# A change to a kernel

A Trainium2 kernel in raw Bass. Each change is traced through the code before it is run; then its result is given, and at the end why.

## The inputs

From the reference program:

~~~python
D_MODEL = 1024
BATCH = 1
SEQ = 512
DEPTH = 1
CHUNK = 64
Q_BLOCK = 128
NORM_EPS = 1e-6
MASK_VALUE = -1e30
TINY = 1e-30
MIX_WIDTH = D_MODEL
HGRN_HEADS = 4
HGRN_WIDTH = MIX_WIDTH // 4
HGRN_KEY_DIM = HGRN_WIDTH // HGRN_HEADS
HGRN_VAL_DIM = HGRN_WIDTH // HGRN_HEADS
POOL_WINDOWS = (2, 4, 8, 16)
POOL_GROUPS = len(POOL_WINDOWS)
POOL_WIDTH = MIX_WIDTH // 4
POOL_GROUP_DIM = POOL_WIDTH // POOL_GROUPS
FOX_HEADS = 8
FOX_WIDTH = MIX_WIDTH // 2
FOX_HEAD_DIM = FOX_WIDTH // FOX_HEADS
IN_WIDTHS = (HGRN_WIDTH, HGRN_WIDTH, HGRN_WIDTH, HGRN_WIDTH,
             POOL_WIDTH, POOL_WIDTH,
             FOX_WIDTH, FOX_WIDTH, FOX_WIDTH, FOX_WIDTH, FOX_HEADS)
IN_WIDTH = int(sum(IN_WIDTHS))
IN_SPLIT_POINTS = tuple(int(v) for v in np.cumsum(IN_WIDTHS)[:-1])
RWKV_HEAD = 64
RWKV_HEADS = D_MODEL // RWKV_HEAD
RWKV_DIM = RWKV_HEADS * RWKV_HEAD
DECAY_LORA = 64
ICLR_LORA = 64
GATE_LORA = 160
GN_EPS = 64e-5
RWKV_COLS = sum(RWKV_SPLIT)
NSA_HEAD = 64
CONV_W = 3
def setup_inputs(seed=0):
    out = dict(first_inputs(seed))
    for name, value in second_inputs(seed + 1).items():
        if name != "x":
            out[name + "_2"] = value
    return out
def setup_inputs(seed=0):
    import zlib
    import numpy as np
    out = dict(_drawn_inputs(seed))
    spreads = {}
    factors = {'rwkv_a0_2': 2.791, 'rwkv_ln_b_2': 4.801, 'cmp_pos_k_2': 8.0, 'ffn_conv_b_2': 4.124}
    for name, (base, spread) in spreads.items():
        noise = np.random.default_rng([zlib.crc32(name.encode()), seed]).standard_normal(out[name].shape)
        drawn = base * np.exp(spread * noise) if base else spread * noise
        out[name] = __import__('jax').numpy.asarray(drawn.astype(out[name].dtype))
    for name, factor in factors.items():
        out[name] = (out[name] * factor).astype(out[name].dtype)
    return out
~~~

## The kernel

This version passes the check below. Parts that the changes do not touch are left out, as marked.

~~~python
import concourse.bass as bass
from concourse import mybir
from contextlib import ExitStack
FP32 = mybir.dt.float32
FP32R = mybir.dt.float32r
ALU = mybir.AluOpType
ACT = mybir.ActivationFunctionType
AX = mybir.AxisListType
P = 128
T = 512
TT = T // P
D = 1024
KT = D // P
DH = 64
# ... lines 15 to 45 left out
N_PCOLS = _pack([("pre_norm", KT), ("mix_pre", KT), ("ffn_pre", KT), ("hgrn_norm", 2), ("pool_scale", 2),
# ... lines 47 to 56 left out
def build_program(nc, d, x_saved, fc_saved, out):
    with ExitStack() as ctx:
        sems = {}
        def sem(name):
            if name not in sems:
                sems[name] = ctx.enter_context(nc.semaphore(name))
            return sems[name]
# ... lines 64 to 66 left out
        par = tensor("par", N_PCOLS)
        stat = tensor("stat", 256)
        start = (nc.sbuf_base + 31) // 32 * 32
        tensor("memory", MEMORY)
# ... lines 71 to 99 left out
        def over(ap, n):
            return ap.unsqueeze(1).broadcast_to([P, n, ap.shape[1]])
        def along(ap, n):
            return ap.unsqueeze(2).broadcast_to([P, ap.shape[1], n])
        def across(col):
            return col.broadcast_to([P, DH])
        ident, head_ones = cst("ident"), cst("head_ones")
# ... lines 107 to 159 left out
        m_gram, m_low, m_blk = view(at, 256), view(at + 256, DH), view(at + 320, DH)
        m_e, m_one = view(at + 384, 2, DH), view(at + 512, DH)
        m_reset = view(at + 576, T)
        at += 1088
        a_r = view(at, 2, TT, 2, P)
        b_h, k_h = view(at + 2048, 2, T), view(at + 3072, 2, T)
        at += 4096
        v_tok, b_tok, k_tok = (view(at + 1024 * n, TT, 256) for n in range(3))
# ... lines 168 to 170 left out
        gram = view(at, TT, 4, 256)
        pw_even, invt, inv, mid = (view(at + 4096 + 1024 * n, TT, 4, DH) for n in range(4))
        pw_odd, pwt = inv, mid
        m_all, s_all, s_part = (view(at + 4096 + 1024 * n, 2, 2, TT, DH) for n in (0, 2, 3))
        s_all = s_all.rearrange("p a b c v -> p (a b c v)").rearrange("p (m n v) -> p m n v", n=2, v=DH)
        ba, br, ka, kr = (gram[:, :, :, n * DH:(n + 1) * DH] for n in range(4))
        r_q, k_q, v_q, lw_q, b_q, pm_q, pi_q, pp_q, av_q, kk_q, t1_q, t2_q = (
            view(1024 * n if n < 4 else at + 1024 * (n - 4), 2, T) for n in range(12))
        x_a, w_a = view(0, TT, 4, P), view(2048, TT, 4, P)
        e_m = [view(2048 + 1024 * m, TT, 4, DH) for m in range(2)]
# ... lines 181 to 184 left out
        v_mid, y_q = (view(1024 * n, TT, 256, of=extra) for n in range(2))
        low = view(2048, TT, 4, DH, of=extra)
        v_by_head = v_mid.rearrange("p c (h v) -> p c h v", v=DH)
        g_q, t3_q = (b_h.rearrange("p n t -> p (n t)"), k_h.rearrange("p n t -> p (n t)"))
        g_q, t3_q = (x.rearrange("p (c x) -> p c x", c=TT) for x in (g_q, t3_q))
# ... lines 190 to 242 left out
        base = {}
# ... lines 244 to 298 left out
        J = {}
        def job(*key):
            J[key] = total[0]
            total[0] += 1
        def twice(q, *kinds):
            for kind in kinds:
                for n in range(2):
                    job(q, kind, n)
        for q in range(4):
# ... lines 308 to 310 left out
            job(q, "k", 1)
            job(q, "r", 0)
            job(q, "ss")
            job(q, "r", 1)
            twice(q, "kk")
            job(q, "v", 0)
            if q:
                twice(q - 1, "out")
            job(q, "v", 1)
            twice(q, "tb", "tk", "low")
            for c in range(TT):
                for x in range(2):
# ... lines 323 to 349 stand in the diff
            twice(q, "s")
            if q < 3:
                job(q + 1, "k", 0)
            twice(q, "y")
            job(q, "st")
        jobs("kcvc", 4)
        twice(3, "out")
        for n in range(8):
            job("q", n)
            for key in ((), ("hidden", 0), ("hidden", 1), ("blocks", 0), ("blocks", 1), ("gates", 0), ("gates", 1), ())[n:n + 1]:
                if key:
                    job(*key)
# ... lines 362 to 381 left out
        def ra(q, kind, n=0):
            return J[q, kind, n]
# ... lines 384 to 390 left out
        def ps(j):
            return bank[bank_use(j)[0]][:, :]
        def wait_full(eng, j):
            b, n = bank_use(j)
            eng.wait_ge(full[b], n + 1)
        def wait_read(eng, j):
            b, n = bank_use(j)
            eng.wait_ge(free[b], n + 1)
        def claim(pe, j):
            b, n = bank_use(j)
            if n:
                pe.wait_ge(free[b], n)
            elif b >= FEW_BANKS:
                pe.wait_ge(sem("hg_taken"), b - FEW_BANKS + 1)
# ... lines 405 to 430 left out
        def tokens(job, w, a, width, rows=D, by_tile=False):
# ... lines 432 to 434 left out
            while k < rows // P:
                nk = min(2 * per_piece, rows // P - k)
                src = w[k * P:(k + nk) * P, a:a + width].rearrange("(k p) c -> p k c", p=P)
# ... lines 438 to 454 left out
        for name, at_ in (("f", 256), ("q", 0), ("ga", 768), ("gb", 1280)):
            first_pair(name, 0, at_)
        tokens(base["p1", "i"], w1, 512, 256)
        for name, at_, pairs in (("gc", 3072, 2), ("u", 1024, 1), ("qc", 1536, 2), ("kc", 2048, 2)):
# ... lines 459 to 510 left out
        def phase_loads(act, name, pairs):
            for dst, src in pairs:
                act.dma_start(dst, src).then_inc(sem("loaded_" + name), 16)
# ... lines 514 to 530 left out
        L_LN = [plan_loads("ln", [(ln_q[:, 0, :], d["g_ln_w"][:, 256 * q:256 * q + 256]),
# ... lines 532 to 586 left out
        def _(sp):
            for i in range(TT):
                sp.dma_start(x_tok[:, i, :], d["x"][i * P:(i + 1) * P, :]).then_inc(x_in[i], 16)
            def load(name, pairs):
                for dst, src in pairs:
                    sp.dma_start(dst, src).then_inc(sem("loaded_" + name), 16)
            for n, loads in enumerate(uses):
# ... lines 594 to 618 left out
                for dst, src in loads:
                    sp.dma_start(dst, src).then_inc(w_loaded[n % RAW_SLOTS], 16)
            for i in range(TT):
                for hf in range(2) if i == TT - 1 else (None,):
                    part = slice(0, D) if hf is None else slice(512 * hf, 512 * hf + 512)
                    sp.wait_ge(sem("result_ready"), i + 1 + (hf or 0))
                    sp.dma_start(out[i * P:(i + 1) * P, part], x_tok[:, i, part]).then_inc(sem("result_out"), 16)
            sp.wait_ge(sem("result_out"), 16 * (TT + 1))
        @block.tensor
        def _(pe):
            def mm(o, w, x, first=True, last=True):
                return pe.matmul(o, w, x, start=first, stop=last)
            def fill(j, ins):
                ins.then_inc(full[bank_use(j)[0]], 1)
            def transposes(j, tiles, width=P):
                claim(pe, j)
                for i, t in enumerate(tiles):
                    ins = pe.transpose(ps(j)[:, i * P:(i + 1) * P], t, ident)
                fill(j, ins)
# ... lines 638 to 647 left out
            def to_channels(j, x, turned=None):
                w = take_piece()
                claim(pe, j)
                for k in range(KT):
                    if turned:
                        wait_read(pe, base[turned] + k)
# ... lines 654 to 656 left out
            def to_tokens(j0, x, width, ready=None, by_tile=False):
                k0, kt = 0, x[0].shape[1]
                while k0 < kt:
                    w = [take_piece()]
                    nk = w[0][0].shape[1]
                    two = by_tile and k0 + 2 * nk == kt
# ... lines 663 to 692 left out
            def attend(name, between=()):
                order = base[name]
                done, quads, quad, probs, pt = ATT[name]
                def scores(s, b):
                    w = (tile_of(s) + 1) * P
                    at_ = b * w if shared(s) else 0
# ... lines 699 to 753 left out
            def level_products(i):
# ... lines 755 to 760 left out
                if LEVELS[i] != 64:
# ... lines 762 to 764 left out
                    for c in range(TT):
                        for n in range(2):
                            at_ = (2 * c + n) * DH
                            for x in range(2):
                                half = slice(x * DH, x * DH + DH)
                                for z in range(2):
                                    tok = slice(c * P + z * DH, c * P + z * DH + DH)
# ... lines 772 to 775 left out
                for pair in range(2):
# ... lines 777 to 779 left out
                    for m in range(4):
                        c, n = 2 * pair + m // 2, m % 2
                        for x in range(2):
                            half = slice(x * DH, x * DH + DH)
                            tok = slice(c * P, (c + 1) * P)
# ... lines 785 to 815 left out
            for n in range(2):
                for c in range(TT):
                    tok = slice(c * P, (c + 1) * P)
# ... lines 819 to 831 left out
            def spread(j, scale, n):
                claim(pe, j)
                for c in range(TT):
                    for x in range(2):
                        at_ = 4 * c + 2 * n + x
# ... lines 837 to 859 left out
            for n in range(3):
                to_channels(base["lora"] + n, h_both, None if n else "n2")
            to_channels(J[0, "k", 0], h_both)
            have(pe, "rwkv")
# ... lines 864 to 885 stand in the diff
                    transposes(J[q, "out", n], [y_q[:, c, n * P:(n + 1) * P] for c in range(TT)])
            def some_channels(j, w, ks):
                for k in ks:
                    ins = mm3(ps(j), [v[:, k, :] for v in w], [v[:, k, :] for v in h_both], k == 0, k == KT - 1)
                return ins
            for q in range(4):
                for kind, half in (("decay", slice(0, 64)), ("a", slice(64, 128))):
                    for n in range(2):
                        j = J[q, kind, n]
                        c0 = (2 * q + n) * P
                        claim(pe, j)
                        fill(j, mm(ps(j), lora_w[half, c0:c0 + P], lo_wa[half, :]))
# ... lines 898 to 908 left out
                fill(J[q, "v", 0], some_channels(J[q, "v", 0], w_v, range(3, KT)))
# ... lines 910 to 913 left out
                for kind, src in (("tb", b_h), ("tk", k_h)):
                    for n in range(2):
                        transposes(J[q, kind, n], [src[:, n, i * P:(i + 1) * P] for i in range(TT)])
                pe.wait_ge(sem("operands_ready"), 2 * (q + 1))
                for x in range(2):
                    claim(pe, J[q, "low", x])
                for c in range(TT):
# ... lines 921 to 929 stand in the diff
                    for x in range(2):
                        claim(pe, J[q, "gram", c, x])
                    for n in range(2):
                        for m, src in enumerate((b_h, k_h)):
# ... lines 934 to 990 stand in the diff
                        tok = slice((2 * g + c) * P, (2 * g + c + 1) * P)
# ... lines 992 to 1021 stand in the diff
                                for z in range(2):
                                    j = J[q, "e", g, z]
                                    for x in range(2):
                                        h = 2 * n + x
                                        ins = mm(ps(j)[both[x], at_:at_ + DH], w_a[both[z], c, h, DH:P],
                                                 b_tok[both[z], c, h * DH:(h + 1) * DH] if m else br[both[z], c, h, :])
                                    if c == 2 * g + 1 and m == 1 and n == 1:
                                        fill(j, ins)
                for z in range(2):
                    claim(pe, J[q, "s", z])
                for c in range(TT):
                    for n in range(2):
                        at_ = P * 2 * n + DH * c
# ... lines 1035 to 1106 left out
            def hidden(m):
# ... lines 1108 to 1110 left out
                for n in range(2):
                    wait_read(pe, base["kcvc"] + 2 * m + n)
# ... lines 1113 to 1205 left out
        def _(act):
# ... lines 1207 to 1212 left out
            def run(o, i, f, **kw):
                return act.activation(o, i, f, **kw)
            def read(j, ins):
                ins.then_inc(free[bank_use(j)[0]], 1)
            def copy_out(j, o, scale=1.0, width=512, parts=slice(0, P)):
                wait_full(act, j)
                read(j, run(o, ps(j)[parts, 0:width], ACT.Copy, scale=scale))
            next_piece = [0]
            def stream_more():
# ... lines 1222 to 1227 left out
                run(hi, raw, ACT.Copy).then_inc(w_hi, 1)
            def stream_to(j, ahead=1):
                while next_piece[0] < min(piece_of[j] + 1 + ahead, len(pieces)):
                    stream_more()
            def hi_of(name, o, i):
                run(o, i, ACT.Copy).then_inc(sem(name + "_hi"), 1)
            def norm_hi(n, gain):
                for k in range(KT):
                    j = base["n%d" % (n + 1)] + k
                    wait_full(act, j)
                    run(h_hi[:, k, :], ps(j), ACT.Copy, scale=params(gain, k)).then_inc(sem("h_hi"), 1)
# ... lines 1239 to 1285 left out
            run(ident_r, ident, ACT.Copy).then_inc(sem("mask_ready"), 1)
# ... lines 1287 to 1293 left out
            for name in P1:
                j = base["p1", name]
                stream_to(j)
                kind, n = name.rstrip("0123456789"), int(name[-1]) if name[-1].isdigit() else 0
# ... lines 1298 to 1346 left out
            for c in range(2):
                act.wait_ge(sem("hg_summed"), c + 1)
                run(hg_o[:, c, :], bank[6 + c][:, :], ACT.Copy).then_inc(sem("hg_taken"), 1)
# ... lines 1350 to 1396 left out
            def to_mix(j, rest):
# ... lines 1398 to 1403 left out
                run(z_pad[:, m % 2, 1:513], ps(j), ACT.Copy)
                read(j, run(z_c[:, m % 2, :], ps(j), ACT.Copy, scale=rest))
            act.wait_ge(sem("rest_ready"), 1)
            for n in range(3):
                to_mix(base["lora"] + n, mu_rest[:, 24 + n:25 + n])
            act.wait_ge(sem("mixed"), 3)
# ... lines 1410 to 1420 stand in the diff
            def y_out(q):
                o = y_q.rearrange("p c (n x v) -> p c n x v", n=2, x=2)
                halves_ = (slice(0, DH), slice(DH, P))
                for x in range(2):
                    j = J[q, "y", x]
                    wait_full(act, j)
                    src = ps(j).rearrange("p (c n v) -> p c n v", c=TT, n=2)
                    if x == 0:
                        ins = run(o[:, :, :, x, :], src, ACT.Copy)
                    else:
                        for z in range(2):
                            ins = run(o[halves_[z], :, :, x, :], src[halves_[1 - z]], ACT.Copy)
# ... lines 1433 to 1439 left out
            for q in range(4):
# ... lines 1441 to 1455 left out
                run(pm_q, b_q, ACT.Exp, bias=stat[:, 32:33], scale=LOG_DECAY).then_inc(sem("decays_ready"), 1)
# ... lines 1457 to 1469 left out
                    act.wait_ge(sem("gates_ready"), q)
                for kind, dst in (("tb", b_tok), ("tk", k_tok), ("tv", v_tok)):
                    for n in range(2):
                        j = J[q, kind, n]
# ... lines 1474 to 1500 stand in the diff
                    stream_to(J[q + 1, "k", 1])
                for x in range(2):
                    wait_read(act, J[q, "y", x])
                run(sq_q, y_q, ACT.Square).then_inc(sem("gn_squared"), 1)
            act.wait_ge(sem("gates_ready"), 4)
            root("gn", 3, stat[:, 56:72], stat[:, 56:72])
            for m, dst in enumerate((xk, xv)):
                for n in range(2):
                    j = base["kcvc"] + 2 * m + n
# ... lines 1510 to 1638 left out
        def _(pool):
            pool_step = sem("pool_step")
            steps = [0]
            def after(ins):
                ins.then_inc(pool_step, 1)
                steps[0] += 1
                pool.wait_ge(pool_step, steps[0])
# ... lines 1646 to 1653 left out
            for c in range(2):
# ... lines 1655 to 1660 left out
                else:
# ... lines 1662 to 1664 left out
                    after(pool.tensor_copy(b[up, 16:528], a[up, 16:528]))
                after(pool.tensor_tensor(b[:, 16:528], b[:, 16:528], inv_count[:, c, :], ALU.mult))
# ... lines 1667 to 1670 left out
            def scale_output(q):
                pool.wait_ge(sem("gates_ready"), q + 1)
                pool.wait_ge(sem("y_scaled"), q + 1)
                after(pool.tensor_tensor(y_q, y_q, g_q, ALU.mult))
                pool.tensor_tensor(y_q, y_q, t3_q, ALU.add).then_inc(sem("rwkv_o_ready"), 1)
# ... lines 1676 to 1699 stand in the diff
                    wait_read(pool, J[q, "tv", n])
                wait_read(pool, J[q, "bonus"])
                v16, t16 = (x.rearrange("p c (h v) -> p (c h) v", v=DH) for x in (v_tok, t3_q))
                after(pool.tensor_tensor(t16, v16, along(bonus, DH), ALU.mult))
                after(pool.tensor_tensor(t3_q, t3_q, over(ln_q[:, 1, :], TT), ALU.add))
                after(pool.tensor_tensor(t3_q, t3_q, g_q, ALU.mult))
                pool.tensor_tensor(g_q, g_q, over(ln_q[:, 0, :], TT), ALU.mult).then_inc(sem("gates_ready"), 1)
            scale_output(3)
        @block.vector
        def _(dve):
# ... lines 1710 to 1715 left out
            def after(step):
                dve.wait_ge(dve_step, step)
            def then(ins):
                after(mark(ins))
            def read(j, ins):
                ins.then_inc(free[bank_use(j)[0]], 1)
            def tt(o, a, b, op):
                return dve.tensor_tensor(o, a, b, op)
# ... lines 1724 to 1735 left out
            def stream_to(j, ahead=1):
                while next_piece[0] < min(piece_of[j] + 1 + ahead, len(pieces)):
                    stream_more()
# ... lines 1739 to 1780 left out
            def attend(name, bias, factor, finish, between=()):
                order = base[name]
                done, quads, _, probs, _ = ATT[name]
                def minimum(s, n):
                    w, j = (tile_of(s) + 1) * P, order["S", s, n]
                    at_ = n // 2 * w if shared(s) else 0
# ... lines 1787 to 1836 left out
            def level_take(i):
# ... lines 1838 to 1850 left out
                for x in range(2):
# ... lines 1852 to 1856 left out
                    for z in range(2):
                        part = slice(z * DH, z * DH + DH)
# ... lines 1859 to 1862 left out
            def state_take(c):
                j = base["hs", c]
                wait_full(dve, j)
                both = over(head_ones, 2)
                p2 = ps(j)[:, 0:256].rearrange("p (n v) -> p n v", n=2)
                if c == 0:
                    read(j, tt(hg_state[:, 0], p2, both, ALU.mult))
                    wait_read(dve, j)
                    ts(stat[:, 34:35], stat[:, 24:25], 1.0).then_inc(sem("hg_states"), 1)
# ... lines 1872 to 1879 left out
            for name in P1:
# ... lines 1881 to 1895 left out
                elif name == "q1":
                    for n in range(2):
                        wait_read(dve, base["p1", f"q{n}"])
                    ts(stat[:, 22:23], q_a[:, 1, 0:1], 1.0).then_inc(sem("silu_done"), 2)
# ... lines 1900 to 1941 left out
            def fox_finish(k, j):
                tiles, tok = slice(2 * (k // TT), 2 * (k // TT) + 2), slice(tile_of(k) * P, (tile_of(k) + 1) * P)
                o = mix_t[:, 4 + 2 * (k // TT):6 + 2 * (k // TT), tok]
                two = ps(j).rearrange("p (m b t) -> p m b t", m=2, b=2)
# ... lines 1946 to 1948 left out
                if k % TT == TT - 1:
                    wait_read(dve, j)
                    ts(stat[:, 161:162], stat[:, 16:17], 1.0).then_inc(sem("mix_ready"), 1)
# ... lines 1952 to 1989 left out
            ts(mu_rest, par[:, at_mu:at_mu + 27], -1.0, 1.0, ALU.mult, ALU.add).then_inc(sem("rest_ready"), 1)
            mixes = [0]
            def mix(j, o, mu):
# ... lines 1993 to 1996 left out
                stt(o, z_pad[:, m % 2, 0:512], mu, z_c[:, m % 2, :], ALU.mult, ALU.add).then_inc(sem("mixed"), 1)
            for n, o in enumerate((lo_wa, lo_g1, lo_g2)):
                mix(base["lora"] + n, o, params("mu_lora", n))
            by_16 = lambda t: t.rearrange("p c (h v) -> p (c h) v", v=DH)
            ms, scale = stat[:, 56:72], stat[:, 72:88]
            def norm_sums(q):
                dve.wait_ge(sem("gn_squared"), q + 1)
                then(dve.reduce_sum(ms, by_16(sq_q), axis=AX.X))
                ts(ms, ms, 1.0 / DH, 64e-5, ALU.mult, ALU.add).then_inc(sem("gn_ms"), 1)
            def norm_scale(q):
                dve.wait_ge(sem("gn_root"), q + 1)
                then(dve.reciprocal(scale, ms))
                tt(by_16(y_q), by_16(y_q), along(scale, DH), ALU.mult).then_inc(sem("y_scaled"), 1)
            def mix_of(q, kind, n):
                o, k = {"r": (r_q, 0), "k": (k_q, 8), "v": (v_q, 16)}[kind]
# ... lines 2012 to 2021 stand in the diff
                mix_of(q, "k", 0)
                stream_to(J[q, "k", 1])
                for n in range(2):
# ... lines 2025 to 2029 left out
                after(m)
# ... lines 2031 to 2074 left out
                for x in range(2):
                    j = J[q, "low", x]
                    wait_full(dve, j)
                    read(j, tt(low[:, :, x:4:2, :], ps(j).rearrange("p (c n s) -> p c n s", c=TT, n=2),
                               m_low.unsqueeze(1).unsqueeze(1).broadcast_to([P, TT, 2, DH]), ALU.mult))
                for c in range(TT):
                    for x in range(2):
                        j = J[q, "gram", c, x]
# ... lines 2083 to 2124 stand in the diff
                    for z in range(2):
                        j = J[q, "e", g, z]
                        wait_full(dve, j)
                        o, e2 = a_r[:, :, two, 1, z * DH:(z + 1) * DH], ps(j).rearrange("p (m n c t) -> p m n c t", m=2, n=2, c=2)
                        tt(o, e2[:, 0], o, ALU.add)
                        read(j, tt(m_all[:, z, :, two, :], e2[:, 1], one, ALU.add))
                for z in range(2):
                    j = J[q, "s", z]
                    wait_full(dve, j)
                    read(j, tt(s_part[:, z].rearrange("p n c v -> p (n c) v"), ps(j).rearrange("p (m v) -> p m v", v=DH),
                               along(last_p[:, z:16:2], DH), ALU.mult))
# ... lines 2136 to 2198 left out
            def block_softmax(i):
# ... lines 2200 to 2208 left out
                tt(s3, s3, along(stat[:, 104:120], 32), ALU.subtract).then_inc(sem("cmp_shifted"), 1)
# ... lines 2210 to 2216 left out
                tt(s3, s3, along(stat[:, 136:152], 32), ALU.mult).then_inc(sem("cmp_probs"), 1)
# ... lines 2218 to 2245 left out
            def nsa_finish(k, j):
                o = nsa_o[:, k // TT, tile_of(k) * P:(tile_of(k) + 1) * P]
                two = ps(j).rearrange("p (m b t) -> p m b t", m=2, b=2)
# ... lines 2249 to 2254 left out
            ts(stat[:, 161:162], stat[:, 16:17], 1.0).then_inc(sem("nsa_o_ready"), 1)
# ... lines 2256 to 2351 left out
    tok = (np.arange(TT)[None, :, None] * P + np.arange(P)[:, None, None]).astype(f)
# ... lines 2353 to 2363 left out
    par = np.zeros((P, N_PCOLS), np.float32)
# ... lines 2365 to 2369 left out
    mu = a["rwkv_mu_2"][0]
# ... lines 2371 to 2419 left out
~~~

## The check

Each version is built for the chip and then run in the instruction-level simulator with its race detector on. The run must end, and the outputs must be finite and agree with the reference within bounds. A version can fail by a data race, a semaphore race, a deadlock, NaN or inf, wrong values, a read of memory that it has not written, or a refusal by the build. The simulator fills memory that was never written with NaN and refuses most reads of bytes that still belong to an earlier tile.

## Change 1, to the kernel above

~~~diff
--- before.py
+++ after.py
@@ -323,27 +323,17 @@
                     job(q, "gram", c, x)
             twice(q, "tv")
             job(q, "bonus")
-            for lev, kinds in enumerate((("pa", "pb"), ("pa", "pb", "pd"), ("pa", "pd"))):
-                for g in range(2):
-                    for kind in kinds:
-                        job(q, kind, g, lev)
+            for kind, lev in (("pa", 0), ("pb", 0), ("g", 0), ("pa", 1), ("pb", 1), ("pd", 1), ("ta", None), ("pa", 2), ("pd", 2),
+                              ("g", 1), ("pd", 3), ("x0", None), ("mu", 0), ("mx", None), ("my", 0), ("mz", None), ("mu", 1),
+                              ("my", 1)):
+                if kind == "g":
+                    job(q, kind, lev)
+                else:
+                    for x in range(2):
+                        job(q, kind, x, *(() if lev is None else (lev,)))
             for g in range(2):
-                job(q, "pd", g, 3)
-                job(q, "x0", g)
-            for g in range(2):
-                job(q, "mx", g)
-                job(q, "mu", g, 0)
-            twice(q, "ta")
-            for g in range(2):
-                job(q, "my", g, 0)
-                job(q, "mz", g)
-            for g in range(2):
-                job(q, "mu", g, 1)
-                job(q, "g", g)
-            for g in range(2):
-                job(q, "my", g, 1)
-            for c in range(TT):
-                job(q, "w", c)
+                for x in range(2):
+                    job(q, "w", x, g)
             for g in range(2):
                 for z in range(2):
                     job(q, "e", g, z)
@@ -864,22 +854,23 @@
             pe.wait_ge(sem("lora_ready"), 1)
             both = (slice(0, DH), slice(DH, P))
             heads = [(n, x, 2 * n + x, both[x]) for n in range(2) for x in range(2)]
-            def pair_of_tiles(j, g, w, x):
-                claim(pe, j)
-                for c in (2 * g, 2 * g + 1):
-                    for h in range(4):
-                        at_ = (4 * (c % 2) + h) * DH
-                        for z in both:
-                            ins = mm(ps(j)[z, at_:at_ + DH], w[z, c, h, :], x[z, c, h, :])
-                fill(j, ins)
-            def turned(j, g, w):
-                claim(pe, j)
-                for c in (2 * g, 2 * g + 1):
-                    for h in range(4):
-                        at_ = (4 * (c % 2) + h) * DH
-                        for z in both:
-                            ins = mm(ps(j)[z, at_:at_ + DH], w[z, c, h, :], ident[z, z])
-                fill(j, ins)
+            def product(kind, w, x, *lev, cross=True, plus=None, plus_for=()):
+                js = [J[(q, kind, n, *lev)] for n in range(2)]
+                for j in js:
+                    claim(pe, j)
+                for c in range(TT):
+                    for n in range(2):
+                        at_ = (2 * c + n) * DH
+                        for par in range(2):
+                            for z in range(2):
+                                rows, o = both[z], ps(js[par])[both[z ^ (par if cross else 0)], at_:at_ + DH]
+                                more = par in plus_for
+                                right = x if x is None else x[rows, c, 2 * n + par, :]
+                                ins = mm(o, w[rows, c, 2 * n + par, :], ident[rows, rows] if x is None else right, True, not more)
+                                if more:
+                                    ins = mm(o, ident[rows, rows], plus[rows, c, 2 * n + par, :], False, True)
+                            if c == TT - 1 and n == 1:
+                                fill(js[par], ins)
             def rwkv_out(q):
                 pe.wait_ge(sem("rwkv_o_ready"), q + 1)
                 for n in range(2):
@@ -921,9 +912,10 @@
                     for n in range(2):
                         at_ = (2 * c + n) * DH
                         for x in range(2):
-                            for z in both:
-                                tok = slice(c * P + z.start, c * P + z.stop)
-                                ins = mm(ps(J[q, "low", x])[z, at_:at_ + DH], a_r[both[x], n, c, 0, z], b_h[both[x], n, tok])
+                            for z in range(2):
+                                tok = slice(c * P + z * DH, c * P + z * DH + DH)
+                                ins = mm(ps(J[q, "low", x])[both[z ^ x], at_:at_ + DH], a_r[both[x], n, c, 0, both[z]],
+                                         b_h[both[x], n, tok])
                             if c == TT - 1 and n == 1:
                                 fill(J[q, "low", x], ins)
                 for c in range(TT):
@@ -934,57 +926,21 @@
                             at_ = 256 * n + P * m
                             for x in range(2):
                                 j = J[q, "gram", c, x]
-                                for z in both:
-                                    tok = slice(c * P + z.start, c * P + z.stop)
-                                    ins = mm(ps(j)[z, at_:at_ + P], src[both[x], n, tok], a_r[both[x], n, c, :, z])
+                                for z in range(2):
+                                    tok = slice(c * P + z * DH, c * P + z * DH + DH)
+                                    w, right = src[both[x], n, tok], a_r[both[x], n, c, :, both[z]]
+                                    if m or x == 0:
+                                        ins = mm(ps(j)[both[z], at_:at_ + P], w, right)
+                                    else:
+                                        for y in range(2):
+                                            ins = mm(ps(j)[both[1 - z ^ y], at_ + DH * y:at_ + DH * y + DH], w, right[:, y, :])
                                 if n == 1 and m == 1:
                                     fill(j, ins)
                 pe.wait_ge(sem("mixed"), 3 + 6 * (q + 1))
                 for n in range(2):
                     transposes(J[q, "tv", n], [v_q[:, n, c * P:(c + 1) * P] for c in range(TT)])
                 by_head(J[q, "bonus"], t1_q)
-                for g in range(2):
-                    pe.wait_ge(sem("powers_started"), 2 * q + g + 1)
-                    for c in (2 * g, 2 * g + 1):
-                        for x in range(2):
-                            wait_read(pe, J[q, "gram", c, x])
-                    pair_of_tiles(J[q, "pa", g, 0], g, ba, pw_even)
-                    pair_of_tiles(J[q, "pb", g, 0], g, pw_even, ba)
-                for g in range(2):
-                    wait_read(pe, J[q, "pa", g, 0])
-                    wait_read(pe, J[q, "pb", g, 0])
-                    pair_of_tiles(J[q, "pa", g, 1], g, pwt, pw_odd)
-                    pair_of_tiles(J[q, "pb", g, 1], g, pw_odd, pwt)
-                    pe.wait_ge(sem("inv_started"), 2 * q + g + 1)
-                    pair_of_tiles(J[q, "pd", g, 1], g, pw_odd, invt)
-                for g in range(2):
-                    wait_read(pe, J[q, "pa", g, 1])
-                    wait_read(pe, J[q, "pb", g, 1])
-                    pair_of_tiles(J[q, "pa", g, 2], g, pwt, pw_even)
-                    wait_read(pe, J[q, "pd", g, 1])
-                    pair_of_tiles(J[q, "pd", g, 2], g, pw_even, invt)
-                pe.wait_ge(sem("v_centred"), q + 1)
-                for g in range(2):
-                    wait_read(pe, J[q, "pa", g, 2])
-                    wait_read(pe, J[q, "pd", g, 2])
-                    pair_of_tiles(J[q, "pd", g, 3], g, pw_odd, invt)
-                    pair_of_tiles(J[q, "x0", g], g, ka, v_by_head)
-                for g in range(2):
-                    wait_read(pe, J[q, "pd", g, 3])
-                    turned(J[q, "mx", g], g, invt)
-                    pe.wait_ge(sem("between_ready"), 4 * q + g + 1)
-                    pair_of_tiles(J[q, "mu", g, 0], g, e_m[0], invt)
-                for n in range(2):
-                    transposes(J[q, "ta", n], [a_r[:, n, c, 0, :] for c in range(TT)])
-                for g in range(2):
-                    wait_read(pe, J[q, "mx", g])
-                    wait_read(pe, J[q, "mu", g, 0])
-                    pair_of_tiles(J[q, "my", g, 0], g, inv, mid)
-                    pair_of_tiles(J[q, "mz", g], g, mid, inv)
-                for g in range(2):
-                    wait_read(pe, J[q, "my", g, 0])
-                    pe.wait_ge(sem("between_ready"), 4 * q + g + 3)
-                    pair_of_tiles(J[q, "mu", g, 1], g, e_m[1], invt)
+                def gates_part(g):
                     j = J[q, "g", g]
                     claim(pe, j)
                     for c in range(2):
@@ -992,30 +948,83 @@
                         mm(ps(j)[:, c * 256:(c + 1) * 256], lo_g1[:, tok], g2_a[:, 256 * q:256 * q + 256], True, False)
                         ins = mm(ps(j)[:, c * 256:(c + 1) * 256], lo_g2[:, tok], g2_b[:, 256 * q:256 * q + 256], False, True)
                     fill(j, ins)
+                def settled(kind, *lev):
+                    for x in range(2):
+                        wait_read(pe, J[(q, kind, x, *lev)])
+                pe.wait_ge(sem("powers_started"), q + 1)
+                for c in range(TT):
+                    for x in range(2):
+                        wait_read(pe, J[q, "gram", c, x])
+                product("pa", ba, pw_even, 0)
+                product("pb", pw_even, ba, 0)
+                gates_part(0)
+                settled("pa", 0)
+                settled("pb", 0)
+                product("pa", pwt, pw_odd, 1)
+                product("pb", pw_odd, pwt, 1)
+                pe.wait_ge(sem("inv_started"), q + 1)
+                product("pd", pw_odd, invt, 1, plus=invt, plus_for=(1,))
+                for x in range(2):
+                    claim(pe, J[q, "ta", x])
+                for c in range(TT):
+                    for n in range(2):
+                        at_ = (2 * c + n) * DH
+                        for x in range(2):
+                            for z in range(2):
+                                ins = mm(ps(J[q, "ta", x])[both[z ^ x], at_:at_ + DH], a_r[both[x], n, c, 0, both[z]],
+                                         ident[both[x], both[x]])
+                            if c == TT - 1 and n == 1:
+                                fill(J[q, "ta", x], ins)
+                settled("pa", 1)
+                settled("pb", 1)
+                product("pa", pwt, pw_even, 2)
+                settled("pd", 1)
+                product("pd", pw_even, invt, 2, plus=invt, plus_for=(1,))
+                gates_part(1)
+                settled("pa", 2)
+                settled("pd", 2)
+                product("pd", pw_odd, invt, 3, plus=invt, plus_for=(1,))
+                pe.wait_ge(sem("v_centred"), q + 1)
+                product("x0", ka, v_by_head)
+                settled("pd", 3)
+                pe.wait_ge(sem("between_ready"), 2 * q + 1)
+                product("mu", e_m[0], invt, 0)
+                product("mx", invt, None)
+                settled("mu", 0)
+                settled("mx")
+                product("my", inv, mid, 0, plus=invt, plus_for=())
+                product("mz", mid, inv, cross=False, plus=inv, plus_for=())
+                settled("my", 0)
+                pe.wait_ge(sem("between_ready"), 2 * q + 2)
+                product("mu", e_m[1], invt, 1)
+                settled("mu", 1)
+                settled("mz")
+                product("my", inv, mid, 1)
+                settled("my", 1)
+                settled("x0")
+                settled("ta")
                 for g in range(2):
-                    wait_read(pe, J[q, "mu", g, 1])
-                    wait_read(pe, J[q, "mz", g])
-                    pair_of_tiles(J[q, "my", g, 1], g, inv, mid)
-                for n in range(2):
-                    wait_read(pe, J[q, "ta", n])
-                for c in range(TT):
-                    if c % 2 == 0:
-                        wait_read(pe, J[q, "my", c // 2, 1])
-                        wait_read(pe, J[q, "x0", c // 2])
-                    j = J[q, "w", c]
-                    claim(pe, j)
-                    for h in range(4):
-                        for z in both:
-                            ins = mm(ps(j)[z, h * P:(h + 1) * P], invt[z, c, h, :], x_a[z, c, h, :])
-                    fill(j, ins)
+                    for x in range(2):
+                        claim(pe, J[q, "w", x, g])
+                    for c in range(2):
+                        for n in range(2):
+                            at_ = (2 * c + n) * P
+                            for x in range(2):
+                                j = J[q, "w", x, g]
+                                for z in range(2):
+                                    h = 2 * n + x
+                                    ins = mm(ps(j)[both[z ^ x], at_:at_ + P], invt[both[z], 2 * g + c, h, :],
+                                             x_a[both[z], 2 * g + c, h, :])
+                                if c == 1 and n == 1:
+                                    fill(j, ins)
                 for kind in ("tb", "tk"):
                     for n in range(2):
                         wait_read(pe, J[q, kind, n])
                 for g in range(2):
                     for z in range(2):
                         claim(pe, J[q, "e", g, z])
+                    settled("w", g)
                     for c in (2 * g, 2 * g + 1):
-                        wait_read(pe, J[q, "w", c])
                         for m in range(2):
                             for n in range(2):
                                 at_ = 256 * m + P * n + DH * (c % 2)
@@ -1410,11 +1419,9 @@
             run(lo_wa[0:64, :], lo_wa[0:64, :], ACT.Tanh)
             run(lo_g1, lo_g1, ACT.Sigmoid)
             run(lo_g2, lo_g2, ACT.Sigmoid).then_inc(sem("lora_ready"), 1)
-            def to_heads(j, o, n=DH):
+            def to_parity(j, o, x):
                 wait_full(act, j)
-                read(j, run(o, ps(j)[:, 0:512].rearrange("p (h x) -> p h x", x=n), ACT.Copy))
-            def to_pair(j, g, o):
-                copy_out(j, o[:, 2 * g:2 * g + 2].rearrange("p c h x -> p (c h x)"))
+                read(j, run(o[:, :, x:4:2, :], ps(j).rearrange("p (c n v) -> p c n v", c=TT, n=2), ACT.Copy))
             def rwkv_out(q):
                 for n in range(2):
                     copy_out(J[q, "out", n], oa_t[:, 2 * q + n, :])
@@ -1474,27 +1481,31 @@
                         wait_full(act, j)
                         read(j, run(dst[:, :, n * P:(n + 1) * P],
                                     ps(j).rearrange("p (c x) -> p c x", c=TT), ACT.Copy))
-                for lev in range(3):
-                    for g in range(2):
-                        to_pair(J[q, "pa", g, lev], g, pw_even if lev == 1 else pw_odd)
-                    if lev == 0:
-                        stream_to(ra(q + 1, "k") if q < 3 else base["kcvc"])
+                to_parity(J[q, "pa", 0, 0], pw_odd, 0)
+                to_parity(J[q, "pb", 0, 0], pwt, 0)
+                copy_out(J[q, "g", 0], g_q[:, 0:2, :].rearrange("p c x -> p (c x)"))
+                stream_to(ra(q + 1, "k") if q < 3 else base["kcvc"])
+                to_parity(J[q, "pa", 0, 1], pw_even, 0)
+                to_parity(J[q, "pb", 0, 1], pwt, 0)
+                to_parity(J[q, "pd", 1, 1], invt, 1)
+                for x in range(2):
+                    to_parity(J[q, "ta", x], x_a[:, :, :, DH:P], x)
+                to_parity(J[q, "pa", 0, 2], pw_odd, 0)
+                to_parity(J[q, "pd", 1, 2], invt, 1)
+                copy_out(J[q, "g", 1], g_q[:, 2:4, :].rearrange("p c x -> p (c x)"))
+                to_parity(J[q, "pd", 1, 3], invt, 1)
+                for x in range(2):
+                    to_parity(J[q, "x0", x], x_a[:, :, :, 0:DH], x)
+                to_parity(J[q, "mu", 0, 0], mid, 0)
+                to_parity(J[q, "mx", 0], inv, 0)
+                to_parity(J[q, "mx", 1], inv, 1)
+                phase_loads(act, "ln", L_LN[q])
+                for x in range(2):
+                    to_parity(J[q, "mu", x, 1], mid, x)
                 for g in range(2):
-                    to_heads(J[q, "x0", g], x_a[:, 2 * g:2 * g + 2, :, 0:DH].rearrange("p c h v -> p (c h) v"))
-                for g in range(2):
-                    to_pair(J[q, "mx", g], g, inv)
-                    to_pair(J[q, "mu", g, 0], g, mid)
-                for n in range(2):
-                    j = J[q, "ta", n]
+                    j = J[q, "w", 0, g]
                     wait_full(act, j)
-                    read(j, run(x_a[:, :, 2 * n:2 * n + 2, DH:P],
-                                ps(j).rearrange("p (c x k) -> p c x k", c=TT, x=2), ACT.Copy))
-                phase_loads(act, "ln", L_LN[q])
-                for g in range(2):
-                    to_pair(J[q, "mu", g, 1], g, mid)
-                    copy_out(J[q, "g", g], g_q[:, 2 * g:2 * g + 2, :].rearrange("p c x -> p (c x)"))
-                for c in range(3):
-                    copy_out(J[q, "w", c], w_a[:, c].rearrange("p h x -> p (h x)"))
+                    read(j, run(w_a[:, 2 * g:2 * g + 2, 0:4:2, :], ps(j).rearrange("p (c n v) -> p c n v", c=2, n=2), ACT.Copy))
                 y_out(q)
                 if q < 3:
                     mix_of(q + 1, "k", 0)
@@ -1676,24 +1687,28 @@
             for q in range(4):
                 if q:
                     scale_output(q - 1)
-                def part(t, g):
-                    return t[:, 2 * g:2 * g + 2].rearrange("p c h x -> p (c h) x")
+                both = (slice(0, DH), slice(DH, P))
                 for x in range(2):
                     wait_read(pool, J[q, "low", x])
+                whole = lambda t: t.rearrange("p c h v -> p (c h) v")
+                pool.tensor_tensor(whole(pw_even), whole(low), over(m_blk, 16), ALU.mult).then_inc(sem("powers_started"), 1)
+                one = m_one.unsqueeze(1).unsqueeze(1).broadcast_to([P, 2, 2, DH])
                 for g in range(2):
-                    pool.tensor_tensor(part(pw_even, g), part(low, g), over(m_blk, 8), ALU.mult).then_inc(
-                        sem("powers_started"), 1)
-                for g in range(2):
+                    two = slice(2 * g, 2 * g + 2)
                     for c in (2 * g, 2 * g + 1):
                         for x in range(2):
                             wait_read(pool, J[q, "gram", c, x])
-                        ins = pool.tensor_tensor(invt[:, c], ba[:, c], over(m_one, 4), ALU.add)
-                    ins.then_inc(sem("inv_started"), 1)
+                    after(pool.tensor_tensor(invt[:, two, 0:4:2, :], ba[:, two, 0:4:2, :], one, ALU.add))
+                    for z, half in enumerate(both):
+                        ins = pool.tensor_tensor(invt[both[1 - z], two, 1:4:2, :], ba[half, two, 1:4:2, :], one[half], ALU.add)
+                        if g == 0 or z == 0:
+                            after(ins)
+                ins.then_inc(sem("inv_started"), 1)
+                pool.wait_ge(sem("inv_started"), q + 1)
                 wait_full(pool, J[q, "tv", 1])
                 for m in range(2):
-                    for g in range(2):
-                        pool.tensor_tensor(part(e_m[m], g), part(low, g), over(m_e[:, m, :], 8), ALU.mult).then_inc(
-                            sem("between_ready"), 1)
+                    pool.tensor_tensor(whole(e_m[m]), whole(low), over(m_e[:, m, :], 16), ALU.mult).then_inc(
+                        sem("between_ready"), 1)
                 have(pool, "ln", q + 1)
                 for n in range(2):
                     wait_read(pool, J[q, "g", n])
@@ -2012,10 +2027,15 @@
                 if (q, kind, n) == (0, "k", 0):
                     dve.wait_ge(x_out, 16)
                 mix(J[q, kind, n], o[:, n, :], params("mu_rkv", k + 2 * q + n))
-            def sum_into(j, g, t):
+            def by_parity(j):
+                return ps(j).rearrange("p (c n v) -> p c n v", c=TT, n=2)
+            def sum_into(j, t, x):
                 wait_full(dve, j)
-                o = t[:, 2 * g:2 * g + 2].rearrange("p c h x -> p (c h x)")
-                read(j, tt(o, o, ps(j), ALU.add))
+                o = t[:, :, x:4:2, :]
+                read(j, tt(o, o, by_parity(j), ALU.add))
+            def to_parity(j, t, x):
+                wait_full(dve, j)
+                read(j, dve.tensor_copy(t[:, :, x:4:2, :], by_parity(j)))
             stream_to(ra(0, "k"))
             for q in range(4):
                 next_k = ra(q + 1, "k") if q < 3 else base["kcvc"]
@@ -2083,42 +2103,41 @@
                         wait_full(dve, j)
                         read(j, tt(gram[:, c, x:4:2, :], ps(j).rearrange("p (n s) -> p n s", n=2), over(m_gram, 2),
                                    ALU.mult))
-                def transposed_power(g, lev):
-                    j = J[q, "pb", g, lev]
-                    wait_full(dve, j)
-                    read(j, dve.tensor_copy(pwt[:, 2 * g:2 * g + 2].rearrange("p c h x -> p (c h x)"), ps(j)))
                 j = J[q, "bonus"]
                 wait_full(dve, j)
                 read(j, dve.tensor_copy(bonus, ps(j)[:, 0:16]))
-                for g in range(2):
-                    transposed_power(g, 0)
+                to_parity(J[q, "pa", 1, 0], pw_odd, 1)
+                to_parity(J[q, "pb", 1, 0], pwt, 1)
                 for n in range(2):
                     wait_read(dve, J[q, "tv", n])
                 then(dve.reduce_sum(stat[:, 36:52], by_16(v_tok), axis=AX.X))
                 then(ts(stat[:, 36:52], stat[:, 36:52], -1.0 / DH))
+                to_parity(J[q, "pa", 1, 1], pw_even, 1)
+                to_parity(J[q, "pb", 1, 1], pwt, 1)
+                dve.wait_ge(sem("inv_started"), q + 1)
+                sum_into(J[q, "pd", 0, 1], invt, 0)
+                to_parity(J[q, "pa", 1, 2], pw_odd, 1)
+                wait_read(dve, J[q, "pd", 0, 1])
+                sum_into(J[q, "pd", 0, 2], invt, 0)
+                tt(by_16(v_mid), by_16(v_tok), along(stat[:, 36:52], DH), ALU.add).then_inc(sem("v_centred"), 1)
+                wait_read(dve, J[q, "pd", 0, 2])
+                sum_into(J[q, "pd", 0, 3], invt, 0)
+                stream_to(next_k)
+                to_parity(J[q, "mu", 1, 0], mid, 1)
+                wait_read(dve, J[q, "pd", 0, 3])
+                wait_read(dve, J[q, "pd", 1, 3])
+                for x in range(2):
+                    sum_into(J[q, "my", x, 0], invt, x)
+                for x in range(2):
+                    wait_read(dve, J[q, "mx", x])
+                    sum_into(J[q, "mz", x], inv, x)
+                for x in range(2):
+                    wait_read(dve, J[q, "my", x, 0])
+                    sum_into(J[q, "my", x, 1], invt, x)
                 for g in range(2):
-                    transposed_power(g, 1)
-                    dve.wait_ge(sem("inv_started"), 2 * q + g + 1)
-                    sum_into(J[q, "pd", g, 1], g, invt)
-                tt(by_16(v_mid), by_16(v_tok), along(stat[:, 36:52], DH), ALU.add).then_inc(sem("v_centred"), 1)
-                for g in range(2):
-                    wait_read(dve, J[q, "pd", g, 1])
-                    sum_into(J[q, "pd", g, 2], g, invt)
-                stream_to(next_k)
-                for g in range(2):
-                    wait_read(dve, J[q, "pd", g, 2])
-                    sum_into(J[q, "pd", g, 3], g, invt)
-                for g in range(2):
-                    wait_read(dve, J[q, "pd", g, 3])
-                    sum_into(J[q, "my", g, 0], g, invt)
-                    wait_read(dve, J[q, "mx", g])
-                    sum_into(J[q, "mz", g], g, inv)
-                for g in range(2):
-                    wait_read(dve, J[q, "my", g, 0])
-                    sum_into(J[q, "my", g, 1], g, invt)
-                j = J[q, "w", 3]
-                wait_full(dve, j)
-                read(j, dve.tensor_copy(w_a[:, 3].rearrange("p h x -> p (h x)"), ps(j)))
+                    j = J[q, "w", 1, g]
+                    wait_full(dve, j)
+                    read(j, dve.tensor_copy(w_a[:, 2 * g:2 * g + 2, 1:4:2, :], ps(j).rearrange("p (c n v) -> p c n v", c=2, n=2)))
                 one = m_one.unsqueeze(1).unsqueeze(1).broadcast_to([P, 2, 2, DH])
                 for g in range(2):
                     two = slice(2 * g, 2 * g + 2)
~~~

### Trace

1. Hunks in order.
 - Job list: `pa`, `pb`, `pd`, `mu`, `my`, `w` keyed by head parity x; order of PSUM bank use changes.
 - PE helpers: `product` replaces `pair_of_tiles` and `turned`; output half is `z ^ par`, optional identity matmul adds `plus`.
 - `low`: odd heads go to the other 64 partitions.
 - Gram: odd heads split so that only `ba` is crossed.
 - PE chain: `gates_part` and `ta` earlier; waits become `settled`; `powers_started`, `inv_started`, `between_ready` counts shrink.
 - ACT: `to_parity` and a new copy order, `g_q`, `ln` loads, `w` banks.
 - Pool: whole-tile masks; `invt` odd heads written across halves.
 - DVE: `by_parity`, `sum_into(j, t, x)`, its share of copies, `w` x=1.

2. Job totals and order. Old: 6+4+4 for pa/pb/pd levels, pd3 2, x0 2, mx 2, mu 4, ta 2, my 4, mz 2, g 2, w 4, wait for the count: pa 6, pb 4, pd 6, x0 2, mx 2, mu 4, ta 2, my 4, mz 2, g 2, w 4 = 38. New, numbered from 0: pa0 0-1, pb0 2-3, g0 4, pa1 5-6, pb1 7-8, pd1 9-10, ta 11-12, pa2 13-14, pd2 15-16, g1 17, pd3 18-19, x0 20-21, mu0 22-23, mx 24-25, my0 26-27, mz 28-29, mu1 30-31, my1 32-33, w 34-37: also 38. PE claims in exactly this order; `w` has g outer and x inner in both places. Every key resolves, for example `J[(q, kind, x, *lev)]` gives (q,"w",x,g) for `settled("w", g)`.

3. Which half does each odd-head tile use? "N" is tokens z at half z, "S" is swapped.
 - `both[z ^ x]` makes `low` S. In the gram, `both[1 - z ^ y]` parses as (1-z)^y: y=0 (`ba`) S, y=1 (`br`) N; m=1 (`ka`,`kr`) N.
 - `pw_even` = low·mask: S. Pool `invt[both[1 - z]]` from `ba[half]`: N.
 - pa0, pb0: S inputs, crossed output N: `pw_odd`, `pwt` N.
 - pa1, pb1: N inputs, output S. pd1: `pw_odd` N with `invt` N, output S; the identity product crosses `invt` too.
 - pa2: S to N. pd2: S with S, to N. pd3: N with N, `invt` ends S.
 - x0: `ka` N, `v_by_head` N, to S. ta: `both[z ^ x]`, S. So both halves of `x_a` are S.
 - mu0: `e_m` S, `invt` S, `mid` N. mx: `inv` N. my0: N to S, added to S `invt`. mz with `cross=False`: N, added to N `inv`. mu1: N. my1: S.
 - w: `invt` S, `x_a` S, output N. The `e` products read `w_a`, `b_tok`, `br`, all N.
 Parities agree everywhere, for masks that repeat every 64 partitions. The mask construction is left out; the two chunks of a tile are treated alike by the old code, which applied one mask to both.

4. Is `invt` added exactly once? For pd, `plus_for=(1,)`: odd heads get it in PSUM and ACT plainly copies; even heads go through `sum_into(..., invt, 0)`. my0 and mz have empty `plus_for`, and DVE sums both parities. my1 has no plus and DVE sums. Once each.

5. Does the extra accumulation suffer from has_written clearing? The first matmul has start, the second follows at once on the same o without start. The Trainium skill (PSUM page) says a start clears the bank for written quadrants and a later write adds where the bit is set. No other start to that bank and quadrant stands between the two. Closed.

6. Row-tile collisions. The PSUM page says different row tiles of one tiling mode writing one bank × quadrant at the same time collide. In `product`, bank par's half z^par (half z for mz, with `cross=False`) is always written from rows z. In `low`, `ta` and gram, bank x is fed only from rows both[x]. In `w`, bank x half z^x comes from rows z. None collides.

7. Can PE, ACT and DVE block each other? Claim k needs job k-8 read. Claims 5,6 need the `tv` reads, which ACT does before pa0. Claim 7 needs bonus, first on DVE. Claim 17 needs pd1 x=0; claims 20,21 need 12 and 13, both ACT, before x0. Claims 36,37 need mz, read before my1 on DVE. x0 needs `v_centred`, signalled after pd2 x=0, which PE filled earlier. mu0 needs `between_ready` 2q+1; Pool needs the `low` and gram reads and `tv` full before it, filled before pa0. ACT's `stream_to` still precedes its level-1 copies and DVE's still follows them. No cycle.

8. Semaphore counts. q=0: `powers_started` 1, `inv_started` 1, `between_ready` 1 and 2. q=2: 3, 3, 5, 6. q=3: 4, 4, 7, 8. Pool increments once, once and twice per q. The last `invt` operation has no `after`, but `pool.wait_ge(sem("inv_started"), q + 1)` follows.

9. Overwrites in the chain. `pw_odd`=`inv`, `pwt`=`mid`. ACT writes `inv` after mx is full, behind pd3 on PE. `mid` is written after mu0 full, behind pa2. For mu1, ACT writes odd `mid` which DVE wrote for mu0: ordered by `settled("mu", 0)` before the later product. mz reads `mid` before mu1. DVE touches odd `invt` in my0 after `wait_read(dve, J[q, "pd", 1, 3])`, and `inv` after waiting on mx. While x=0 is being summed, PE may still read x=1 heads; `x:4:2` keeps the bytes disjoint. PE takes `settled("mz")` before my1.

10. Aliases with moved writes. `g_q` is `b_h`: ACT now writes it after g0 is full. PE's reads of `b_h` (tb, low, gram) all stand before it, and matmuls complete in program order per the TensorE page. `x_a` covers `r_q` and `k_q`, and ta is now earlier; it still follows operands_ready and the bonus product of `t1_q`. The makers of `t1_q` are in left-out lines, but its value exists before bonus. `w_a` covers `e_m`; its first write follows w full, behind mu1. `e_m` covers `v_q`; Pool still waits for `tv` 1 full.

11. Is the crossed Pool write legal? Both inputs start on the same half with shape [64,2,2,64]; only the output starts on the other half. All operands are SBUF, so the PSUM ban does not apply. The Trainium skill describes cores serving their own 16 partitions but does not state that an output must start where its input starts. This stays as a residual risk. ACT's `y_out` moves halves similarly, though on another engine.

12. Shapes: `by_parity` gives [P,4,2,64] = 512 columns, matching `t[:, :, x:4:2, :]`; w gives [P,2,2,128], also 512. The local `par` inside `product` hides the parameter tensor only there, and nothing in the body uses it.

13. Weighing: no certain fault found. The riskiest new accesses are the half-crossed `invt` writes by Pool and the early `g_q` over `b_h`; the first is closed for ordering by `inv_started`, the second by `wait_full` on g0 behind the gram products. The forecast is a pass, with doubt left in the omitted mask and alias lines and in the Pool operand rule.

Verdict before the run: it passes the check (chance of passing: 77 in 100).

### Result

The version passed the check.

## Why change 1 passed

A near version read memory that it had not written, or went out of bounds:

~~~text
RuntimeError: Attempt to read data for sbuf tensor stat (id: 8) accessed memory that's uninitialized
~~~

From that version to this one:

~~~diff
--- before.py
+++ after.py
@@ -334,5 +334,5 @@
             for g in range(2):
                 for x in range(2):
-                    job(q, "w", g, x)
+                    job(q, "w", x, g)
             for g in range(2):
                 for z in range(2):
@@ -1006,10 +1006,10 @@
                 for g in range(2):
                     for x in range(2):
-                        claim(pe, J[q, "w", g, x])
+                        claim(pe, J[q, "w", x, g])
                     for c in range(2):
                         for n in range(2):
                             at_ = (2 * c + n) * P
                             for x in range(2):
-                                j = J[q, "w", g, x]
+                                j = J[q, "w", x, g]
                                 for z in range(2):
                                     h = 2 * n + x
@@ -1504,5 +1504,5 @@
                     to_parity(J[q, "mu", x, 1], mid, x)
                 for g in range(2):
-                    j = J[q, "w", g, 0]
+                    j = J[q, "w", 0, g]
                     wait_full(act, j)
                     read(j, run(w_a[:, 2 * g:2 * g + 2, 0:4:2, :], ps(j).rearrange("p (c n v) -> p c n v", c=2, n=2), ACT.Copy))
@@ -1701,6 +1701,9 @@
                     after(pool.tensor_tensor(invt[:, two, 0:4:2, :], ba[:, two, 0:4:2, :], one, ALU.add))
                     for z, half in enumerate(both):
-                        after(pool.tensor_tensor(invt[both[1 - z], two, 1:4:2, :], ba[half, two, 1:4:2, :], one[half], ALU.add))
-                pool.tensor_copy(stat[0:1, 251:252], stat[0:1, 251:252]).then_inc(sem("inv_started"), 1)
+                        ins = pool.tensor_tensor(invt[both[1 - z], two, 1:4:2, :], ba[half, two, 1:4:2, :], one[half], ALU.add)
+                        if g == 0 or z == 0:
+                            after(ins)
+                ins.then_inc(sem("inv_started"), 1)
+                pool.wait_ge(sem("inv_started"), q + 1)
                 wait_full(pool, J[q, "tv", 1])
                 for m in range(2):
@@ -2133,5 +2136,5 @@
                     sum_into(J[q, "my", x, 1], invt, x)
                 for g in range(2):
-                    j = J[q, "w", g, 1]
+                    j = J[q, "w", 1, g]
                     wait_full(dve, j)
                     read(j, dve.tensor_copy(w_a[:, 2 * g:2 * g + 2, 1:4:2, :], ps(j).rearrange("p (c n v) -> p c n v", c=2, n=2)))
~~~

The easiest break is the handover of `invt`. Pool builds it with separate writes: for each `g`, one over the even heads and two that cross partition halves for the odd heads. That makes six, and PE, ACT and DVE then work on the buffer. Five writes go through `after`. The sixth, at `g == 1` and `z == 1`, carries `ins.then_inc(sem("inv_started"), 1)`. One count per q therefore means all six have completed. `pool.wait_ge(sem("inv_started"), q + 1)` also holds Pool's own later work. PE waits for the count before `product("pd", pw_odd, invt, 1, plus=invt, plus_for=(1,))`, and DVE before its first `sum_into`.

The near version put the increment on a dummy, `pool.tensor_copy(stat[0:1, 251:252], stat[0:1, 251:252])`. A copy onto itself still reads its source, and the message names `stat` as uninitialized. The deciding rule is the check's own: no read of memory never written. Carrying the count on the last real write removes that read.

The values hold because the `z ^ x` and `z ^ par` placements agree: for the odd heads `low` and the first `pw_even` are swapped, the level-0 products `pw_odd` and `pwt` and the first `invt` are straight, and `invt` and `x_a` are both swapped at `w`, whose output is straight again.

The trace in hindsight. The forecast was right. Step 3 decided it, with step 8 for the handover: the parity chain ends straight, and the `inv_started` counts match. Recounted: 38 jobs both before and after, 512 columns per `by_parity` view, and `inv_started` at 3 and 4 for q=2 and q=3. Step 7 assumed that a claim waits for the job eight earlier, though the bank map is left out. Steps 3 and 10 leaned on left-out masks and on the unseen makers of `t1_q`. The pass settles in the simulator that the crossed Pool write of step 11 is accepted and that the omitted masks fit; a chip run is not run.

To carry over. When a change moves a completion count among Pool writes, check that it sits on the last real write. If a dummy instruction carries it instead, check that the bytes it reads were written.
